# A change to a kernel

A Trainium2 kernel in raw Bass. Each change is traced through the code before it is run; then its result is given, and at the end why.

## The inputs

From the reference program:

~~~python
D_MODEL = 2048
BATCH = 1
SEQ = 256
DEPTH = 2
GRID_W = 64
CTX_LEN = 256
HEAD_DIM = 128
N_Q_HEADS = 8
N_KV_HEADS = 2
Q_PER_KV = N_Q_HEADS // N_KV_HEADS
ATTN_W = N_Q_HEADS * HEAD_DIM
KV_W = N_KV_HEADS * HEAD_DIM
Q_BLOCK = 128
ATTN_SCALE = HEAD_DIM ** -0.5
ROPE_THETA = 10000.0
AXIS_DIM = HEAD_DIM // 2
N_FREQ = AXIS_DIM // 2
CONV_CH = 1024
CONV_WIDTH = 31
CHUNK = 128
SGU_W = D_MODEL
SGU_GROUPS = 8
SGU_GW = SGU_W // SGU_GROUPS
EV_SPLITS = [KV_W, 2 * KV_W, 2 * KV_W + ATTN_W, 2 * KV_W + 2 * ATTN_W,
             2 * KV_W + 2 * ATTN_W + 2 * CONV_CH]
EV_IN = 2 * KV_W + 2 * ATTN_W + 3 * CONV_CH
EV_MIX = ATTN_W + CONV_CH
OD_IN = 3 * SGU_W
N_EVEN = (DEPTH + 1) // 2
N_ODD = DEPTH // 2
EPS = 1e-6
_first_inputs = first_inputs
_narrow_inputs = first_inputs
DEPTH_2 = 1
ATTN_HEADS = 8
ATTN_HEAD_DIM = 128
ATTN_WIDTH = ATTN_HEADS * ATTN_HEAD_DIM
SSM_WIDTH = D_MODEL // 4
SSM_GROUP = 16
SSM_GROUPS = SSM_WIDTH // SSM_GROUP
SSM_STATE = 64
DT_MIN = 1e-3
def setup_inputs(seed=0):
    out = dict(first_inputs(seed))
    for name, value in second_inputs(seed + 1).items():
        if name != "x":
            out[name + "_2"] = value
    return out
def setup_inputs(seed=0):
    import zlib
    import numpy as np
    out = dict(_drawn_inputs(seed))
    spreads = {}
    factors = {'b_ada_2': 8.0,
     'norm1_w_2': 8.0,
     'b_forget_2': 8.0,
     'q_norm_w_2': 8.0,
     'k_norm_w_2': 8.0,
     'ssm_A_re_2': 64.0,
     'ssm_A_im_2': 64.0,
     'ssm_log_dt_2': 64.0,
     'ssm_B_re_2': 64.0,
     'ssm_B_im_2': 64.0,
     'ssm_C_re_2': 64.0,
     'ssm_C_im_2': 64.0,
     'ssm_D_2': 8.0,
     'w_glu_2': 8.0,
     'b_glu_2': 8.0,
     'w_ssm_up_2': 3.148,
     'norm2_w_2': 8.0,
     'w_peer_q_2': 4.836,
     'peer_sub_keys_2': 4.858,
     'peer_u_2': 5.439,
     'peer_v_2': 4.847}
    for name, (base, spread) in spreads.items():
        noise = np.random.default_rng([zlib.crc32(name.encode()), seed]).standard_normal(out[name].shape)
        drawn = base * np.exp(spread * noise) if base else spread * noise
        out[name] = __import__('jax').numpy.asarray(drawn.astype(out[name].dtype))
    for name, factor in factors.items():
        out[name] = (out[name] * factor).astype(out[name].dtype)
    return out
~~~

## The kernel

This version passes the check below. Parts that the changes do not touch are left out, as marked.

~~~python
from contextlib import ExitStack
import concourse.bass as bass
from concourse import mybir
from concourse.alu_op_type import AluOpType as ALU
import numpy as np
F32 = mybir.dt.float32
U32 = mybir.dt.uint32
ACT = mybir.ActivationFunctionType
AX = mybir.AxisListType.X
P = 128
TOK = 256
D = 2048
DT = D // P
EPS = 1e-6
CHUNK = 2048
SLOTS = 4
HEADS = 8
HD = 128
# ... lines 19 to 35 left out
LATE_FROM = 104
FREED = 32
# ... lines 38 to 43 stand in the diff
HALF = D // 2
NEG = -1e30
# ... lines 46 to 59 left out
CHUNK0, UNIT0 = {}, {}
_c = _u = 0
for _n, _k, _g in STREAM:
    CHUNK0[_n], UNIT0[_n] = _c, _u
# ... lines 64 to 74 left out
COLUMNS_ON_PE = [1, 4, 6, 9, 12, 14]
# ... lines 76 to 90 left out
    stream, first = MIDDLE[name]
    return UNIT0[stream] + first
def middle_chunk(name):
    stream, first = MIDDLE[name]
# ... lines 95 to 173 left out
def build(nc, xT, ctxT, consts, conds, conds_by_row, vecs, weights, first, ada, keysT, wsT, bs, peer_u, v_rows, v_blocks, out):
    x_kept = nc.dram_tensor("x_kept", (P, 2 * D), F32).ap()
    with ExitStack() as ctx:
# ... lines 177 to 183 left out
        proj = sb("proj", [P, 48, TOK])
        ring = sb("ring", [P, SLOTS, CHUNK])
        ring_at = nc.sbuf_base - 4 * SLOTS * CHUNK
# ... lines 187 to 192 stand in the diff
        mods = sb("mods", [P, 14 * 16])
        gs = sb("gs", [P, 16])
        gs2 = sb("gs2", [P, 16])
        rstd = sb("rstd", [P, TOK])
        small = sb("small", [P, 192])
        powers = sb("powers", [P, 8, 2, 16])
        seeds = sb("seeds", [P, 2, 16, 16])
# ... lines 200 to 205 stand in the diff
        B7 = ctx.enter_context(nc.psum_tensor("B7", [P, 512], F32))
        O = [B6, B7]
# ... lines 208 to 210 left out
        def V(name):
            a, w = VEC[name]
            return vec[:, a:a + w]
        def mod(name):
            return mods[:, 16 * MOD[name]:16 * MOD[name] + 16]
        def flat(ap):
            return ap.rearrange("p a b -> p (a b)")
# ... lines 218 to 221 left out
        ident, ones = C("ident"), C("ones")
# ... lines 223 to 238 left out
        eps = small[:, 8:9]
        var2 = att[:, 1536:1792]
        cum, bias_left = att[0:16, 1024:1280], att[0:16, 1280:1536]
        f_min, f_exp_row = att[0:16, 1536:1792], att[0:16, 1792:2048]
        part_sums, f_parts = att[:, 1792:2048], att[:, 1024:1280]
# ... lines 244 to 252 left out
        middle_in = {"od": (h, half_sums), "gates": (h, gate_sums), "gates_late": (h, gate_sums),
                     "od_out": (proj[:, 16:32, :], sums_at(0)), "w_out": (proj[:, 0:16, :], sums_at(16))}
        late_squares = flat(proj[:, 32:48, :])
        def weight_sums(name, i):
# ... lines 257 to 262 stand in the diff
        v_tok = [flat(proj[:, 8 * tk:8 * tk + 8, :]) for tk in range(2)]
        v_sums, v_mean, v_std = small[:, 176:184], small[:, 184:186], small[:, 186:188]
# ... lines 265 to 301 left out
        w_in = [sem(f"w_in{s}") for s in range(SLOTS)]
        ada_in = [sem(f"ada_in{s}") for s in range(FIRST_SLOTS)]
        unit_done, unit_evac = sem("unit_done"), sem("unit_evac")
# ... lines 305 to 307 left out
        sum_in, sum_done, std_ready = sem("sum_in"), sem("sum_done"), sem("std_ready")
        folded, var_in = sem("folded"), sem("var_in")
        group_sums, group_sums_kept = sem("group_sums"), sem("group_sums_kept")
        h_scaled, h_ready, hc_ready = sem("h_scaled"), sem("h_ready"), sem("hc_ready")
# ... lines 312 to 328 left out
        g3_done, g3_ready = sem("g3_done"), sem("g3_ready")
# ... lines 330 to 349 left out
        def _(sp):
# ... lines 351 to 390 left out
            for i, (part, tk) in enumerate(((0, 0), (1, 0), (1, 1), (0, 1))):
                sp.wait_ge(out_ready, i + 1)
                sp.dma_start(out[tk * P:(tk + 1) * P, part * HALF:(part + 1) * HALF],
                             x_tok[:, tk * D + part * HALF:tk * D + (part + 1) * HALF]).then_inc(stored, 16)
            sp.wait_ge(stored, 64)
        @block.gpsimd
        def _(pool):
            pool.wait_ge(x_in[0], 16)
            halves = C("halves").unsqueeze(1).unsqueeze(3).to_broadcast([P, 16, 2, 16])
            def expand(dst, name):
                columns = V(name).rearrange("p (a c) -> p a c", a=16)
                return nc.gpsimd.tensor_tensor(dst.rearrange("p (a h c) -> p a h c", a=16, h=2),
                                               columns.unsqueeze(2).to_broadcast([P, 16, 2, 16]), halves, ALU.mult)
# ... lines 404 to 414 stand in the diff
                if n == ADA0 + 16 * 7 + SLOTS:
                    expand_b()
# ... lines 417 to 419 left out
                elif n >= FIRST_SLOTS:
                    t, part = (n - FIRST_SLOTS) // 2, n % 2
                    if t in COLUMNS_ON_PE:
                        pool.wait_ge(group_sums, COLUMNS_ON_PE.index(t) + 1)
# ... lines 424 to 427 left out
                if n == FIRST_SLOTS - 2:
                    pool.wait_ge(sum_done, 1)
                pool.dma_start(ada_at(n), ada[n]).then_inc(ada_in[ada_slot(n)], 16)
            pool.wait_ge(ada_used, ADA_USED0 + 16 * len(ADA))
            for n in range(2 * NSLOT):
# ... lines 433 to 435 left out
                if before is None and n >= EARLY:
                    pool.wait_ge(unit_done, NUNIT - SLOTS + 1 + RING_ROWS.index(ROW_SLOT[n]))
# ... lines 438 to 456 left out
        def _(pe):
            unit_bank = lambda u: G[u % 2]
# ... lines 459 to 469 left out
            def dense(name, rhss, k=DT, first=0, count=None, fresh=None, coming=None, bank_free=False):
                per = len(rhss)
                n = dict((a, b) for a, b, _ in STREAM)[name]
                count = n if count is None else count
                c0, u0 = CHUNK0[name] + first, UNIT0[name] + first * per
                def chunk(j, i):
                    c = c0 + j
                    pe.wait_ge(w_in[c % SLOTS], 16 * (c // SLOTS + 1) + 16 * i)
                    for e in range(per):
                        u = u0 + j * per + e
                        if u >= 2 and not bank_free:
                            pe.wait_ge(unit_evac, u - 1 + i * SLOTS * per)
                        unit(c % SLOTS, e * k * P if per * k == DT else 0, k, rhss[e], u, unit_bank(u),
                             fresh if j == 0 and e == 0 else None, coming if j == 0 and e == 0 else None)
                whole = count // SLOTS
                if whole >= 2 and u0 >= 2 and (SLOTS * per) % 2 == 0:
                    with pe.Fori(0, whole) as i:
                        for j in range(SLOTS):
                            chunk(j, i)
                    for j in range(whole * SLOTS, count):
                        chunk(j, 0)
                else:
                    for j in range(count):
                        chunk(j, 0)
            def last_unit(name, rhs, sums_within):
                c, u = CHUNK0[name] + DT - 1, UNIT0[name] + DT - 1
                pe.wait_ge(w_in[c % SLOTS], 16 * (c // SLOTS + 1))
                pe.wait_ge(unit_evac, u - 1)
                for t in range(DT):
                    if t == DT // 2:
                        sums_within()
# ... lines 501 to 518 stand in the diff
                    if t % (at_a_time or n) == 0:
                        sums[0] += 1
                        pe.wait_ge(sum_in, sums[0])
                    mm = nc.tensor.matmul(bank[:, 0:TOK], lhsT=ones, rhs=src[:, t * TOK:(t + 1) * TOK],
                                          start=(t == 0), stop=(t == n - 1))
                mm.then_inc(sum_done, 1)
            def sum_piece(t, n, added, squares):
                sums[0] += 1
                pe.wait_ge(sum_in, sums[0])
                if n == 4:
                    at = t * P if added is att else t * TOK
                    return nc.tensor.matmul(B7[:, 0:TOK], lhsT=ones, rhs=added[:, at:at + TOK], start=(t == 0), stop=False)
                for e in range(t, t + n):
# ... lines 532 to 546 stand in the diff
                    c = e % 4
                    mm = nc.tensor.matmul(B6[32 * c:32 * c + 32, 0:TOK], lhsT=gs2[:, e:e + 1].to_broadcast([P, 32]),
                                          rhs=late_squares[:, e * TOK:(e + 1) * TOK],
# ... lines 550 to 557 stand in the diff
                pe.wait_ge(head_sq, heads_n[0])
                for i in range(2):
# ... lines 560 to 696 left out
            def ez_and_mean():
                ez(6)
                pe.wait_ge(unit_evac, UNIT0["ez"] + 7)
                feature_sum(flat(proj[:, 8:16, :]), CONV_T, bank=G[1])
            def ez_after_mean():
                pe.wait_ge(sum_in, sums[0] + 1)
                ez(8)
            def zb_and_variance():
                zb(2)
                pe.wait_ge(unit_evac, UNIT0["ez"] + 9)
                feature_sum(flat(proj[:, 16:24, :]), CONV_T, bank=G[1])
            def zb_after_variance():
                pe.wait_ge(std_ready, 3)
                zb(3)
            attention(0, 4, lambda hh: proj[:, hh, :], lambda hh: kv_keys[:, hh // 4, :],
                      lambda hh, kt: vtok[:, kt * 256 + (hh // 4) * P:kt * 256 + (hh // 4 + 1) * P],
                      sq[:, 2048:3072], False,
                      {0: lambda: ez(4, 2), 1: ez_and_mean, 2: lambda: ez(7), 3: ez_after_mean, 4: zb_and_variance,
# ... lines 715 to 721 stand in the diff
                w11, _, w21, w22 = [ring[:, c % SLOTS, 512 * j:512 * (j + 1)] for j in range(4)]
                t1, t2, t3, t4 = weight_sums(name, i)
                products = ((rhs[:, k, 0:P], w11), (rhs[:, 8 + k, 0:P], w21), (s2[:, k, :], t2), (s3[:, k, :], t3),
                            (s1[:, k, :], t1), (s4[:, k, :], w22), (rhs[:, 8 + k, P:2 * P], t4))
                pe.wait_ge(w_in[c % SLOTS], 16 * (c // SLOTS + 1))
# ... lines 727 to 734 left out
                mm.then_inc(unit_done, 1)
            def middle_by_sevens(name):
                rhs, sums = middle_in[name]
                stream, first = MIDDLE[name]
                u = middle_unit(name)
                for k in range(8):
                    waits = {}
                    if k == 0:
                        waits = {2: ((halves_made, HALVES_MADE[name]),), 6: ((unit_evac, u),)}
                        if name == "gates_late":
                            waits[0] = ((unit_evac, u - 2),)
                    by_sevens(name, rhs, sums, middle_banks[name], middle_chunk(name) + k, k, k, waits)
# ... lines 747 to 749 left out
                for f in range(8):
                    for tk in range(2):
                        mm = nc.tensor.transpose(M[:, f * TOK + tk * P:f * TOK + (tk + 1) * P],
# ... lines 753 to 763 stand in the diff
                for k in range(8):
                    i = 8 * part + k
# ... lines 766 to 768 left out
                    elif k == 0:
                        waits = {6: ((unit_evac, UNIT0["wv"]),)}
                    by_sevens("wv", h, half_sums, seven_banks, CHUNK0["wv"] + i, i, k, waits)
# ... lines 772 to 800 left out
            middle_by_sevens("od_out")
            residual_sums(0)
            dense("od_out", [proj[:, 16:32, :]], first=14, count=1)
# ... lines 804 to 812 stand in the diff
                                      start=(t < 4), stop=(t >= DT - 4))
            mm.then_inc(group_sums, 1)
            def fold_forget():
                pe.wait_ge(group_sums_kept, len(COLUMNS_ON_PE) + 2)
                nc.tensor.matmul(B7[0:16, TOK:2 * TOK], lhsT=C("fold"), rhs=f_parts, start=True, stop=True).then_inc(folded, 1)
# ... lines 818 to 881 left out
            pe.wait_ge(unit_evac, UNIT0["v2"] + 8)
# ... lines 883 to 896 left out
            dense("gates", [h], first=22, count=2)
            dense("w_out", [proj[:, 0:16, :]], first=0, count=4,
# ... lines 899 to 912 stand in the diff
                if n >= 2:
                    pe.wait_ge(ht_copied, n - 1)
# ... lines 915 to 918 left out
            def key_scores(r):
                if r == 0:
                    pe.wait_ge(keys_in, 16)
                pe.wait_ge(unit_evac, UNIT0["peer_q"] + r + 1)
                if r >= 2:
                    pe.wait_ge(sc_copied, r - 1)
                for half in range(2):
# ... lines 926 to 936 stand in the diff
                if r > 2:
                    key_scores(r - 1)
# ... lines 939 to 947 left out
            def turn_coefs(tk):
                pe.wait_ge(coef_ready, tk + 1)
                nc.tensor.transpose(turned_coefs[tk], dots[:, 1, tk, :], ident).then_inc(turned, 1)
# ... lines 951 to 1044 left out
        def _(act):
            def leave(u, dst, func, i=0, per=0, scale=1.0, bias=0.0):
                act.wait_ge(unit_done, u + 1 + i)
                nc.scalar.activation(dst, G[u % 2][:, 0:TOK], func, bias=bias, scale=scale).then_inc(unit_evac, 1)
            def leave_many(u0, tile0, n, func):
                if n >= 8:
                    with act.Fori(0, n // 4) as i:
                        for j in range(4):
                            leave(u0 + j, flat(proj[:, :, :])[:, bass.ds((tile0 + j) * TOK + i * (4 * TOK), TOK)], func, i=4 * i)
                else:
                    for j in range(n):
                        leave(u0 + j, proj[:, tile0 + j, :], func)
            def leave_gated(u0, gate, tiles_=range(DT)):
                for n in tiles_:
                    leave(u0 + n, h[:, n, :], ACT.Identity, scale=gate[:, n:n + 1])
            def leave_middle(name, dst, func, gate=None):
                act.wait_ge(mid_turned, TURNED[name])
                first = MIDDLE[name][1]
                for f in range(first, first + 8):
                    nc.scalar.activation(dst[:, f, :], M[:, (f - first) * TOK:(f - first + 1) * TOK], func,
                                         scale=1.0 if gate is None else gate[:, f:f + 1]).then_inc(unit_evac, 1)
# ... lines 1066 to 1072 stand in the diff
                act.wait_ge(sum_done, sums[0])
                nc.scalar.activation(rstd[:, :], bank[:, 0:TOK], ACT.Sqrt, bias=eps, scale=1.0 / n).then_inc(std_ready, 1)
# ... lines 1075 to 1081 stand in the diff
                            act.wait_ge(shift_done, tiles_on_dve_before(t) + 1)
                    nc.scalar.activation(h[:, t, :], h[:, t, :], ACT.Identity, bias=shift[:, t:t + 1],
                                         scale=gs[:, t:t + 1]).then_inc(h_ready, 1)
                    if t in after:
                        after[t]()
# ... lines 1087 to 1092 stand in the diff
                act.wait_ge(head_sums, hn[0])
                used = slice(0, 16 * n)
                nc.scalar.activation(head_rows[used, row, :], (B6 if row else M)[used, 0:TOK], ACT.Sqrt,
                                     bias=eps[used, :], scale=1.0 / HD).then_inc(head_std, 1)
            def softmax_steps(base, nk, pt, scale, between={}):
                w = nk * P
                def exps(hh):
# ... lines 1100 to 1102 left out
                    for qt in range(2):
                        src = M[:, qt * w:(qt + 1) * w] if nk == 4 else att[:, qt * w:(qt + 1) * w]
                        nc.scalar.activation(att[:, qt * w:(qt + 1) * w], src, ACT.Exp, bias=small[:, 2 + qt:3 + qt],
                                                 scale=scale, accum_out=small[:, 4 + qt:5 + qt]).then_inc(exp_done, 1)
                exps(0)
                for hh in range(HEADS):
# ... lines 1109 to 1111 left out
                    nc.scalar.activation(pt, M[:, 1024:1024 + nk * 256], ACT.Copy).then_inc(pt_copied, 1)
# ... lines 1113 to 1149 left out
            def modulate_ctx(first):
                for t in range(first, first + 8):
                    nc.scalar.activation(hc[:, t, :], hc[:, t, :], ACT.Identity, bias=mod("shift0c")[:, t:t + 1],
                                         scale=small[:, 176 + t:177 + t]).then_inc(hc_ready, 1)
# ... lines 1154 to 1175 left out
            nc.scalar.activation(sq[:, 3072:4096], M[:, 1024:2048], ACT.Copy).then_inc(v_ready, 1)
            def ez(first, count=1):
                leave_many(UNIT0["ez"] + first, 25 + first, count, ACT.Silu)
            def conv_silu():
                act.wait_ge(conv_normed, 1)
                for t in range(CONV_T):
                    nc.scalar.activation(proj[:, 8 + t, :], proj[:, 8 + t, :], ACT.Silu, bias=V("ln_b")[:, t:t + 1],
                                         scale=V("ln_g")[:, t:t + 1]).then_inc(conv_act, 1)
# ... lines 1184 to 1192 left out
                          {0: lambda: ez(4, 2), 1: lambda: ez(6), 2: lambda: ez(7), 3: lambda: ez(8), 4: zb_and_std,
                           5: lambda: zb(3), 6: zb_and_conv, 7: lambda: zb(5, 3)})
# ... lines 1195 to 1205 stand in the diff
            leave_many(u + 12, 28, 4, ACT.Gelu_apprx_tanh)
            for part in range(2):
                for n, (tk, half) in enumerate(((0, 0), (1, 1), (0, 1), (1, 0))):
                    act.wait_ge(v_block, 4 * part + n + 1)
                    if part == 1 and n == 0:
                        act.sem_inc(unit_evac, 7)
                    elif n == 3:
                        act.sem_inc(unit_evac, 8 - 7 * part)
# ... lines 1214 to 1217 left out
            leave_many(UNIT0["oz"], 32, 2, ACT.Silu)
            act.wait_ge(v_var_in, 1)
            nc.scalar.activation(v_std, v_std, ACT.Sqrt, bias=eps, scale=1.0 / D).then_inc(v_std_out, 1)
            leave_many(UNIT0["oz"] + 2, 34, 12, ACT.Silu)
# ... lines 1222 to 1235 stand in the diff
                act.wait_ge(ssm_bt, 1)
                nc.scalar.activation(sq[:, 0:1024], M[:, 0:1024], ACT.Copy).then_inc(ssm_btc, 1)
# ... lines 1238 to 1249 left out
            def values_by_token(part, banks):
                act.wait_ge(unit_done, UNIT0["v2"] + 4 * part + 4)
                for tk in range(2):
                    at = 20 + 4 * tk + 2 * part
                    nc.scalar.activation(flat(proj[:, at:at + 2, :]), banks[tk][:, 0:512], ACT.Copy).then_inc(unit_evac, 2)
# ... lines 1255 to 1272 left out
            act.wait_ge(unit_evac, UNIT0["attn_up"])
# ... lines 1274 to 1280 left out
            act.wait_ge(unit_done, UNIT0["gates"])
            leave_many(UNIT0["gates"], 0, 2, ACT.Sigmoid)
            leave_middle("gates", proj[:, :, :], ACT.Sigmoid)
            leave_many(UNIT0["gates"] + 10, 10, 2, ACT.Sigmoid)
            leave_middle("gates_late", proj[:, :, :], ACT.Sigmoid)
# ... lines 1286 to 1291 stand in the diff
            def keep_scores(r):
                act.wait_ge(sc_done, r + 1)
                for tk in range(2):
                    ins = nc.scalar.activation(scores[tk][:, r * P:(r + 1) * P], O[r % 2][:, tk * P:(tk + 1) * P], ACT.Copy)
                ins.then_inc(sc_copied, 1)
            def to_tokens(dst, n):
                act.wait_ge(ht_done, n + 1)
                b = n % 4
# ... lines 1300 to 1308 stand in the diff
                leave(UNIT0["peer_q"] + r, proj[:, r, :], ACT.Copy)
                if r > 2:
# ... lines 1311 to 1318 left out
            def keep_picks(tk):
                act.wait_ge(turned, 2 * tk + 1)
                nc.scalar.activation(kept[:, tk * 256:(tk + 1) * 256], turned_picks[tk], ACT.Copy).then_inc(turned_kept, 1)
# ... lines 1322 to 1325 left out
            def keep_coefs(tk):
                act.wait_ge(turned, 2 * tk + 2)
                nc.scalar.activation(kept_coef[:, tk * P:(tk + 1) * P], turned_coefs[tk], ACT.Copy).then_inc(turned_kept, 1)
            def one_hots(g):
# ... lines 1330 to 1332 left out
                for s in range(2):
                    for k in range(4):
                        ins = nc.scalar.activation(both[:, s, k * P:(k + 1) * P], C("iota_keys"), ACT.Abs,
                                                   bias=kept_idx(s, 4 * g + k), scale=-1.0)
# ... lines 1337 to 1341 left out
                for k in range(4):
                    ins = nc.scalar.activation(both[:, 0, k * P:(k + 1) * P], both[:, 0, k * P:(k + 1) * P], ACT.Copy,
                                               scale=kept_coef[:, 4 * g + k:4 * g + k + 1])
# ... lines 1345 to 1387 left out
            def weigh_hot(g):
                act.wait_ge(hot_marked, g + 1)
                far = hot[1][:, g % 2, 0, :]
                for k in range(4):
                    n = P + 4 * g + k
                    ins = nc.scalar.activation(far[:, k * P:(k + 1) * P], far[:, k * P:(k + 1) * P], ACT.Copy,
                                               scale=kept_coef[:, n:n + 1])
# ... lines 1395 to 1409 left out
        def _(dve):
            V_ = nc.vector
            counts = {}
            def step(ins, on=None):
                s, key = (dve_step, "step") if on is None else (on, on.name)
                counts[key] = counts.get(key, 0) + 1
                ins.then_inc(s, 1)
                dve.wait_ge(s, counts[key])
            tt = V_.tensor_tensor
            sums = {"sum": 0, "std": 0}
# ... lines 1420 to 1451 left out
            def mods_from(g):
                dve.wait_ge(ada_used, ADA_USED0 + 16 * (g + 1))
            def norm_weight(dst, norm, scale):
                step(V_.scalar_tensor_tensor(out=dst, in0=scale, scalar=1.0, in1=norm, op0=ALU.add, op1=ALU.mult))
# ... lines 1456 to 1615 left out
            for k in range(4):
                dve.wait_ge(x_in[k], 16)
                four = flat(x[:, 4 * k:4 * k + 4, :])
                squares = sq[:, 4 * k * TOK:4 * (k + 1) * TOK]
# ... lines 1620 to 1702 left out
            dve.sem_inc(sum_in, 1)
# ... lines 1704 to 1718 left out
            dve.wait_ge(unit_evac, UNIT0["zb"] + 4)
            step(tt(conv[:, 0:6, :], conv[:, 0:6, :], proj[:, 32:38, :], ALU.mult), on=mix_ready)
            ada_part(1, 5, 4)
            dve.wait_ge(unit_evac, UNIT0["zb"] + 6)
            step(tt(conv[:, 6:8, :], conv[:, 6:8, :], proj[:, 38:40, :], ALU.mult), on=mix_ready)
            def add_residual(name, k, added=None, kept=sq):
                t, n = PIECES[k]
                dve.wait_ge(unit_evac, UNIT0[name] + t + n)
                xs, squares = flat(x[:, t:t + n, :]), kept[:, t * TOK:(t + n) * TOK]
                step(tt(xs, xs, flat(h[:, t:t + n, :]), ALU.add))
                step(tt(squares, xs, xs, ALU.mult), on=None if n == 4 else sum_in)
                if n == 4:
                    add_tiles(squares if added is None else added[:, 512 * k:512 * k + 512], squares, 4)
# ... lines 1732 to 1741 stand in the diff
                step(tt(s1, h21, h22, ALU.add), on=halves_made)
                step(tt(s2, s1, h11, ALU.subtract), on=halves_made)
                step(tt(s3, h11, h21, ALU.subtract), on=halves_made)
                step(tt(s4, h12, s2, ALU.subtract), on=halves_made)
            def sum_weights(name, i):
# ... lines 1747 to 1749 left out
                dve.wait_ge(w_in[c % SLOTS], 16 * (c // SLOTS + 1))
                if i >= 2:
                    dve.wait_ge(unit_done, u - 1)
# ... lines 1753 to 1756 left out
            def join_middle(name):
# ... lines 1758 to 1773 left out
                dve.wait_ge(unit_done, middle_unit(name) + 8)
                step(tt(c21, c21, p4, ALU.add), on=halves_made)
            ada_part(1, 9, 6)
            add_residual("ev_out", 0)
            ada_part(1, 15, 1)
# ... lines 1779 to 1791 stand in the diff
            for i in range(8):
                sum_weights("od", i)
# ... lines 1794 to 1797 left out
            def leave_sevens(part):
# ... lines 1799 to 1818 left out
                dve.wait_ge(unit_done, UNIT0["wv"] + 8 * part + 8)
# ... lines 1820 to 1897 left out
            dve.wait_ge(sum_done, 6)
            step(V_.tensor_scalar(var2, B7[:, 0:TOK], EPS / D, EPS * EPS, ALU.mult, ALU.add))
            dve.wait_ge(folded, len(COLUMNS_ON_PE) + 1)
            step(V_.scalar_tensor_tensor(out=var2, in0=B6[:, TOK:2 * TOK], scalar=1.0 / D, in1=var2, op0=ALU.mult, op1=ALU.add), on=var_in)
            sums["std"] += 1
# ... lines 1903 to 1908 stand in the diff
                times(tmp4, c, d)
                step(tt(dst, dst, tmp4, op), on=on)
            dve.wait_ge(folded, len(COLUMNS_ON_PE) + 2)
# ... lines 1912 to 1981 left out
            for i in range(8):
                sum_weights("gates_late", i)
                if i == 2:
                    dve.wait_ge(unit_evac, gates + 10)
# ... lines 1986 to 1993 left out
            dve.wait_ge(unit_evac, gates + 12)
            step(tt(part(8, 4), part(8, 4), part(28, 4), ALU.mult))
            dve.wait_ge(unit_evac, gates + 20)
# ... lines 1997 to 2001 left out
            dve.wait_ge(unit_evac, gates + 24)
# ... lines 2003 to 2007 left out
            for i in range(8):
# ... lines 2009 to 2011 left out
                elif i == 3:
                    add_residual("w_out", 0, kept=late_squares)
                elif i > 1:
# ... lines 2015 to 2032 stand in the diff
            tvp = [tile(36), rstd[:, :]]
# ... lines 2034 to 2208 left out
    first = early.reshape(DT, P, FIRST * P)
# ... lines 2210 to 2223 left out
        if any(w is m for m in (u_, od_out_, w_out_)):
# ... lines 2225 to 2277 left out
~~~

## The check

Each version is built for the chip and then run in the instruction-level simulator with its race detector on. The run must end, and the outputs must be finite and agree with the reference within bounds. A version can fail by a data race, a semaphore race, a deadlock, NaN or inf, wrong values, a read of memory that it has not written, or a refusal by the build. The simulator fills memory that was never written with NaN and refuses most reads of bytes that still belong to an earlier tile.

## Change 1, to the kernel above

~~~diff
--- before.py
+++ after.py
@@ -38,6 +38,8 @@
 V_ON_PE = [4 + 5 * i for i in range(8)]
 EARLY_DENSE = {8: 0, 12: 1, 16: 2, 20: 3, 24: 4, 28: 5, 25: 6, 29: 7}
 PAIRS = P // 2
+BESIDE = 260
+BORDER = {"od": 1, "w_in": 2, "peer_q": 3}
 BSLOTS = 3
 FIRST_OUT = NSLOT + 48
 DENSE_OUT = 2 * NSLOT - 8
@@ -187,6 +189,7 @@
         aring = sb("aring", [P, SLOTS, CHUNK])
         acc = sb("acc", [P, 2, CHUNK])
         sq = sb("sq", [P, DT * TOK])
+        sq_at = nc.sbuf_base - 4 * DT * TOK
         att = sb("att", [P, CONV_T * PADW])
         cst = sb("cst", [P, NCONST])
         vec = sb("vec", [P, D])
@@ -200,6 +203,7 @@
         dots = sb("dots", [P, 2, 2, P])
         head_rows = dots[:, :, :, :].rearrange("p a b c -> p a (b c)")
         mix = [nc.alloc_sbuf_tensor_at(f"mix{k}", [P, P // FREED, P, FREED], F32, offset=at) for k, at in enumerate((x_at, ring_at))]
+        across = nc.alloc_sbuf_tensor_at("across", [P, DT, BESIDE], F32, offset=sq_at)
         M = ctx.enter_context(nc.psum_tensor("M", [P, 2048], F32))
         G = [ctx.enter_context(nc.psum_tensor(f"G{i}", [P, 512], F32)) for i in range(2)]
         B6 = ctx.enter_context(nc.psum_tensor("B6", [P, 512], F32))
@@ -257,6 +261,11 @@
             if name in ("gates", "gates_late"):
                 return gate_weight_sums[i % 2]
             return [sq[:, (i % 2) * D + 512 * k:(i % 2) * D + 512 * (k + 1)] for k in range(4)]
+        unnormed = {"od": flat(proj[:, :, :])[:, 48 * TOK - DT * BESIDE:].rearrange("p (t c) -> p t c", t=DT),
+                    "w_in": across, "peer_q": across}
+        unnormed_bank = {"od": [M[:, 0:512], M[:, 512:1024]], "w_in": [M[:, 0:512], M[:, 512:1024]], "peer_q": G}
+        shift_products = small[:, 188:190]
+        pieces_in = {}
         spare_bank = G[1 - UNIT0["oz"] % 2]
         seven_banks = [M[:, 512 * i:512 * (i + 1)] for i in range(4)] + [B6[:, :], B7[:, :], spare_bank[:, :]]
         middle_banks = {name: seven_banks[0:6] + [G[1 - middle_unit(name) % 2][:, :]] for name in MIDDLE}
@@ -404,11 +413,11 @@
             def expand_b():
                 pool.wait_ge(consts_in, 32)
                 pool.wait_ge(tables_ready, 1)
-                pool.wait_ge(sum_done, 6)
+                pool.wait_ge(unit_done, UNIT0["w_in"] + 2)
                 expand(att[:, 0:512], "B_re")
                 expand(att[:, 512:1024], "B_im").then_inc(ssm_bc, 1)
             def expand_c():
-                pool.wait_ge(h_scaled, 10)
+                pool.wait_ge(h_scaled, 14)
                 expand(sq[:, 1024:1536], "C_re")
                 expand(sq[:, 1536:2048], "C_im").then_inc(ssm_c, 1)
             for n in range(ADA0 + 16 * len(ADA)):
@@ -501,18 +510,29 @@
                     mm = nc.tensor.matmul(unit_bank(u)[:, 0:TOK], lhsT=ring[:, c % SLOTS, t * P:(t + 1) * P],
                                           rhs=rhs[:, t, :], start=(t == 0), stop=(t == DT - 1))
                 mm.then_inc(unit_done, 1)
-            def two_fresh_units(name, fresh):
-                c0, u0 = CHUNK0[name], UNIT0[name]
+            def two_units_unnormed(name, within):
+                c0, u0, xs, banks = CHUNK0[name], UNIT0[name], unnormed[name], unnormed_bank[name]
                 for j in range(2):
                     pe.wait_ge(w_in[(c0 + j) % SLOTS], 16 * ((c0 + j) // SLOTS + 1))
-                    pe.wait_ge(unit_evac, u0 + j - 1)
-                for t in range(DT):
-                    pe.wait_ge(h_ready, 16 * fresh + t + 1)
+                for i in range(DT + 2):
+                    if i in within:
+                        within[i]()
                     for j in range(2):
-                        mm = nc.tensor.matmul(unit_bank(u0 + j)[:, 0:TOK], lhsT=ring[:, (c0 + j) % SLOTS, t * P:(t + 1) * P],
-                                              rhs=h[:, t, :], start=(t == 0), stop=(t == DT - 1))
-                        if t == DT - 1:
-                            mm.then_inc(unit_done, 1)
+                        t = i - 2 * j
+                        if t == 0:
+                            pe.wait_ge(unit_evac, u0 + j - 1)
+                        if 0 <= t < DT:
+                            if j == 0:
+                                pe.wait_ge(h_ready, 32 * BORDER[name] - 16 + t + 1)
+                            mm = nc.tensor.matmul(banks[j if name != "peer_q" else (u0 + j) % 2][:, 0:TOK + 1],
+                                                  lhsT=ring[:, (c0 + j) % SLOTS, t * P:(t + 1) * P],
+                                                  rhs=xs[:, t, 0:TOK + 1], start=(t == 0), stop=(t == DT - 1))
+                            if t == DT - 1:
+                                mm.then_inc(unit_done, 1)
+            def units_normed(name):
+                pe.wait_ge(unit_evac, UNIT0[name])
+                dense(name, [h], first=2, count=2, fresh=2 * BORDER[name], bank_free=True)
+                pe.wait_ge(unit_evac, UNIT0[name] + 2)
             sums = [0]
             def feature_sum(src, n, at_a_time=None, bank=B7):
                 for t in range(n):
@@ -532,15 +552,17 @@
                     mm = nc.tensor.matmul(B7[:, 0:TOK], lhsT=ones, rhs=squares[:, e * TOK:(e + 1) * TOK], start=False,
                                           stop=(e == DT - 1))
                 return mm
-            def residual_sum(squares, *pieces):
+            def residual_sum(name, squares, *pieces):
                 for k in pieces:
                     t, n = PIECES[k]
                     mm = sum_piece(t, n, squares, squares)
+                    pieces_in[name, k] = sums[0]
                     if k == len(PIECES) - 1:
                         mm.then_inc(sum_done, 1)
             def residual_sums(k):
                 t, n = PIECES[k]
                 mm = sum_piece(t, n, att, late_squares)
+                pieces_in["od_out", k] = sums[0]
                 if k == len(PIECES) - 1:
                     mm.then_inc(sum_done, 1)
                 for e in range(t, t + n):
@@ -550,8 +572,9 @@
                                           start=(e < 4), stop=(e >= DT - 4))
                 if k == len(PIECES) - 1:
                     mm.then_inc(group_sums, 1)
-                    pe.wait_ge(group_sums_kept, len(COLUMNS_ON_PE) + 1)
-                    nc.tensor.matmul(B6[:, TOK:2 * TOK], lhsT=ones, rhs=part_sums, start=True, stop=True).then_inc(folded, 1)
+            def fold_sums():
+                pe.wait_ge(group_sums_kept, len(COLUMNS_ON_PE) + 1)
+                nc.tensor.matmul(B6[:, TOK:2 * TOK], lhsT=ones, rhs=part_sums, start=True, stop=True).then_inc(folded, 1)
             heads_n = [0, 0]
             def head_sum(n, squares=head_sq_at, row=0):
                 heads_n[0] += 1
@@ -715,7 +738,7 @@
                        5: zb_after_variance, 6: lambda: zb(4), 7: lambda: zb(5, 3)})
             dense("ev_out", [proj], first=0, count=4, coming=[(mix_ready, 1, range(0, 14)), (mix_ready, 2, range(14, 16))])
             dense("ev_out", [proj], first=4, count=10)
-            residual_sum(sq, 0, 1)
+            residual_sum("ev_out", sq, 0, 1)
             dense("ev_out", [proj], first=14, count=1)
             def by_sevens(name, rhs, sums, banks, c, i, k, n_waits):
                 s1, s2, s3, s4 = sums
@@ -753,11 +776,10 @@
                                                  out[2 * tk + f // 4][:, f % 4 * P:(f % 4 + 1) * P], ident)
                 mm.then_inc(mid_turned, 1)
                 dense(stream, [rhs], first=first + 9, count=1, bank_free=True)
-            residual_sum(sq, 2)
-            last_unit("ev_out", proj, lambda: residual_sum(sq, 3))
-            residual_sum(sq, 4)
-            two_fresh_units("od", 1)
-            dense("od", [h], first=2, count=2)
+            residual_sum("ev_out", sq, 2)
+            last_unit("ev_out", proj, lambda: residual_sum("ev_out", sq, 3))
+            two_units_unnormed("od", {3: lambda: residual_sum("ev_out", sq, 4)})
+            units_normed("od")
             middle_by_sevens("od")
             dense("od", [h], first=14, count=2)
             def values_by_sevens(part):
@@ -804,9 +826,8 @@
             residual_sums(1)
             residual_sums(2)
             last_unit("od_out", proj[:, 16:32, :], lambda: residual_sums(3))
-            residual_sums(4)
-            two_fresh_units("w_in", 2)
-            dense("w_in", [h], first=2, count=2)
+            two_units_unnormed("w_in", {3: lambda: residual_sums(4), 6: fold_sums})
+            units_normed("w_in")
             for t in range(DT):
                 c, at = t % 4, VEC["w_f"][0] + 16 * t
                 mm = nc.tensor.matmul(B7[32 * c:32 * c + 32, 0:TOK], lhsT=vec[:, at:at + 32], rhs=h[:, t, :],
@@ -899,14 +920,16 @@
                   coming=[(merged, 1, [0, 1, 2, 3, 4, 5, 6, 7, 12, 13, 14, 15]), (merged, 2, range(8, 12))])
             middle_by_sevens("w_out")
             dense("w_out", [proj[:, 0:16, :]], first=14, count=1)
-            residual_sum(late_squares, 0, 1, 2)
-            last_unit("w_out", proj[:, 0:16, :], lambda: residual_sum(late_squares, 3))
-            residual_sum(late_squares, 4)
+            residual_sum("w_out", late_squares, 0, 1, 2)
+            last_unit("w_out", proj[:, 0:16, :], lambda: residual_sum("w_out", late_squares, 3))
+            two_units_unnormed("peer_q", {3: lambda: residual_sum("w_out", late_squares, 4)})
+            def spread_gate(first):
+                for t in range(first, first + 8):
+                    mm = nc.tensor.matmul(M[:, t * P:(t + 1) * P], lhsT=mod("gate3")[:, t:t + 1].to_broadcast([P, P]),
+                                          rhs=ident, start=True, stop=True)
+                return mm
             pe.wait_ge(ada_used, ADA_USED0 + 16 * len(ADA))
-            for t in range(DT):
-                mm = nc.tensor.matmul(M[:, t * P:(t + 1) * P], lhsT=mod("gate3")[:, t:t + 1].to_broadcast([P, P]), rhs=ident,
-                                      start=True, stop=True)
-            mm.then_inc(g3_done, 1)
+            spread_gate(0)
             def turn_to_tokens(src, n):
                 b = n % 4
                 half = (b % 2) * 1024
@@ -926,11 +949,12 @@
                     mm = nc.tensor.matmul(O[r % 2][:, half * P:(half + 1) * P], lhsT=proj[:, r, half * P:(half + 1) * P],
                                           rhs=keys[:, r * P:(r + 1) * P], start=True, stop=True)
                 mm.then_inc(sc_done, 1)
-            two_fresh_units("peer_q", 3)
+            key_scores(0)
+            key_scores(1)
+            spread_gate(8).then_inc(g3_done, 1)
+            pe.wait_ge(h_ready, 32 * BORDER["peer_q"] + DT)
             pe.wait_ge(g3_ready, 1)
             turn_to_tokens(h, 0)
-            key_scores(0)
-            key_scores(1)
             turn_to_tokens(h, 1)
             for r in range(2, 16):
                 dense("peer_q", [h], first=r, count=1)
@@ -1066,7 +1090,7 @@
             def leave_gated_middle(name, gate):
                 leave_gated(UNIT0[name], gate, range(4))
                 leave_middle(name, h, ACT.Identity, gate)
-                leave_gated(UNIT0[name], gate, range(12, DT))
+                leave_gated(UNIT0[name], gate, [12])
             sums = [0]
             def std(n, count=1, bank=B7):
                 sums[0] += count
@@ -1075,7 +1099,7 @@
             def modulate(nth, shift, after={}):
                 for t in range(DT):
                     if nth:
-                        act.wait_ge(h_scaled, 5 * (nth - 1) + (t > 0) + t // 4 + 1)
+                        act.wait_ge(h_scaled, 7 * (nth - 1) + (t > 0) + t // 4 + 1)
                     else:
                         act.wait_ge(first_scaled, t + 1)
                         if t not in COLUMNS_ON_PE:
@@ -1087,6 +1111,28 @@
                     if not nth and t + 1 in COLUMNS_ON_PE:
                         act.wait_ge(group_sums, COLUMNS_ON_PE.index(t + 1) + 1)
                         nc.scalar.activation(column_sums, B7[:, 0:TOK], ACT.Copy).then_inc(group_sums_kept, 1)
+            def scale_unnormed(name, behind, k, shift, tiles_):
+                act.wait_ge(sum_in, pieces_in[behind, k])
+                nc.scalar.activation(unnormed[name][:, tiles_[0]:tiles_[-1] + 1, TOK], shift[:, tiles_[0]:tiles_[-1] + 1], ACT.Copy)
+                for t in tiles_:
+                    nc.scalar.activation(unnormed[name][:, t, 0:TOK], x[:, t, :], ACT.Copy,
+                                         scale=gs[:, t:t + 1]).then_inc(h_ready, 1)
+                if 14 in tiles_:
+                    nc.scalar.activation(small[:, 10:11], eps, ACT.Sqrt)
+            def leave_unnormed(name, tile0, func):
+                for j in range(2):
+                    act.wait_ge(h_scaled, 7 * (BORDER[name] - 1) + 5 + j + 1)
+                    nc.scalar.activation(proj[:, tile0 + j, :], proj[:, tile0 + j, :], func,
+                                         bias=shift_products[:, j:j + 1]).then_inc(unit_evac, 1)
+            def leave_last(name, behind, gate, shift):
+                u = UNIT0[behind]
+                scale_unnormed(name, behind, 2, shift, range(0, 4))
+                leave_gated(u, gate, [13])
+                scale_unnormed(name, behind, 2, shift, range(4, 12))
+                leave_gated(u, gate, [14])
+                scale_unnormed(name, behind, 3, shift, range(12, 15))
+                leave_gated(u, gate, [15])
+                scale_unnormed(name, behind, 4, shift, [15])
             hn = [0]
             def head_stds(n, row=0):
                 hn[0] += 1
@@ -1195,11 +1241,13 @@
             act.dma_start(att[:, 0:1024], wsT).then_inc(spatial_in, 16)
             act.dma_start(att[:, 1024:2048], bs.partition_broadcast(P)).then_inc(spatial_in, 16)
             act.wait_ge(ada_used, ADA_USED0 + 16)
-            leave_gated(UNIT0["ev_out"], mod("gate0"))
+            leave_gated(UNIT0["ev_out"], mod("gate0"), range(13))
+            leave_last("od", "ev_out", mod("gate0"), mod("shift1"))
             std(D)
             modulate(1, mod("shift1"))
             u = UNIT0["od"]
-            leave_many(u, 16, 4, ACT.Gelu_apprx_tanh)
+            leave_unnormed("od", 16, ACT.Gelu_apprx_tanh)
+            leave_many(u + 2, 18, 2, ACT.Gelu_apprx_tanh)
             act.wait_ge(trig_in, 1)
             nc.scalar.activation(small[:, 64:96], small[:, 64:96], ACT.Sin).then_inc(trig_out, 1)
             leave_middle("od", proj[:, 16:32, :], ACT.Gelu_apprx_tanh)
@@ -1222,14 +1270,16 @@
             leave_many(UNIT0["oz"] + 14, 46, 2, ACT.Silu)
             act.wait_ge(ada_used, ADA_USED0 + 64)
             leave_gated_middle("od_out", mod("gate1"))
+            leave_last("w_in", "od_out", mod("gate1"), mod("shift2"))
             act.wait_ge(group_sums, len(COLUMNS_ON_PE) + 1)
             nc.scalar.activation(part_sums, B6[:, 0:TOK], ACT.Copy, scale=1.0 / 32).then_inc(group_sums_kept, 1)
             act.wait_ge(var_in, 1)
             nc.scalar.activation(var2, var2, ACT.Sqrt).then_inc(std_ready, 1)
             modulate(2, mod("shift2"))
+            leave_unnormed("w_in", 0, ACT.Identity)
             std(D)
             u = UNIT0["w_in"]
-            leave_many(u, 0, 4, ACT.Copy)
+            leave_many(u + 2, 2, 2, ACT.Copy)
             act.wait_ge(group_sums, len(COLUMNS_ON_PE) + 2)
             nc.scalar.activation(f_parts, B7[:, 0:TOK], ACT.Copy).then_inc(group_sums_kept, 1)
             def copy_b():
@@ -1286,6 +1336,7 @@
             leave_many(UNIT0["gates"] + 20, 24, 4, ACT.Sigmoid)
             act.wait_ge(ada_used, ADA_USED0 + 112)
             leave_gated_middle("w_out", mod("gate2"))
+            leave_last("peer_q", "w_out", mod("gate2"), mod("shift3"))
             act.dma_start(keys, keysT).then_inc(keys_in, 16)
             std(D)
             modulate(3, mod("shift3"))
@@ -1300,9 +1351,11 @@
                 half = (b % 2) * 1024
                 nc.scalar.activation(dst[:, (b // 2) * D + half:(b // 2) * D + half + 1024], M[:, half:half + 1024],
                                      ACT.Copy).then_inc(ht_copied, 1)
-            leave_many(UNIT0["peer_q"], 0, 2, ACT.Copy)
+            leave_unnormed("peer_q", 0, ACT.Identity)
             keep_scores(0)
             keep_scores(1)
+            act.wait_ge(g3_done, 1)
+            nc.scalar.activation(att[:, 0:D], M[:, :], ACT.Copy).then_inc(g3_ready, 1)
             to_tokens(sq, 0)
             to_tokens(sq, 1)
             for r in range(2, 16):
@@ -1732,10 +1785,16 @@
             def scaled_into_h(by):
                 for t, n in ((0, 1), (1, 3), (4, 4), (8, 4), (12, 4)):
                     step(tt(h[:, t:t + n, :], x[:, t:t + n, :], over_tiles(by, n), ALU.mult), on=h_scaled)
-            def normed_into_h(norm, scale):
-                norm_weight(gs[:, :], norm, scale)
+            def scale_units(name, tile0, by):
+                for j in range(2):
+                    dve.wait_ge(unit_done, UNIT0[name] + j + 1)
+                    bank = unnormed_bank[name][j if name != "peer_q" else (UNIT0[name] + j) % 2]
+                    step(V_.tensor_copy(shift_products[:, j:j + 1], bank[:, TOK:TOK + 1]))
+                    step(tt(proj[:, tile0 + j, :], bank[:, 0:TOK], by, ALU.mult), on=h_scaled)
+            def normed_into_h(name, tile0):
                 root()
                 scaled_into_h(rstd[:, :])
+                scale_units(name, tile0, rstd[:, :])
             def sum_halves(src, sums):
                 h11, h12, h21, h22 = src[:, 0:8, 0:P], src[:, 8:16, 0:P], src[:, 0:8, P:2 * P], src[:, 8:16, P:2 * P]
                 s1, s2, s3, s4 = sums
@@ -1779,13 +1838,14 @@
             ada_part(2, 0, 7)
             add_residual("ev_out", 1)
             ada_part(2, 7, 9)
+            mods_from(1)
+            mods_from(2)
+            norm_weight(gs[:, :], V("norm_g1"), mod("scale1"))
             add_residual("ev_out", 2)
             add_residual("ev_out", 3)
             add_residual("ev_out", 4)
-            mods_from(1)
-            mods_from(2)
-            normed_into_h(V("norm_g1"), mod("scale1"))
-            dve.wait_ge(h_ready, 2 * DT)
+            normed_into_h("od", 16)
+            dve.wait_ge(h_ready, 3 * DT)
             sum_halves(h, half_sums)
             state_tables()
             ada_part(3, 0, 2)
@@ -1903,6 +1963,7 @@
             dve.wait_ge(std_ready, sums["std"])
             step(V_.reciprocal(var2, var2))
             scaled_into_h(var2)
+            scale_units("w_in", 0, var2)
             root()
             def cross(dst, a, b, c, d, op, on=None):
                 times(dst, a, b)
@@ -2015,18 +2076,17 @@
                     ada_tiles(1)
             join_middle("w_out")
             ada_tiles(4)
+            mods_from(7)
+            mods_from(8)
+            norm_weight(gs[:, :], V("norm2_w"), mod("scale3"))
             add_residual("w_out", 1, kept=late_squares)
             add_residual("w_out", 2, kept=late_squares)
             ada_tiles(1)
             add_residual("w_out", 3, kept=late_squares)
             for left in late_tiles:
                 ada_part(*left, 1)
-            mods_from(7)
-            mods_from(8)
             add_residual("w_out", 4, kept=late_squares)
-            normed_into_h(V("norm2_w"), mod("scale3"))
-            dve.wait_ge(g3_done, 1)
-            step(V_.tensor_copy(att[:, 0:D], M[:, :]), on=g3_ready)
+            normed_into_h("peer_q", 0)
             tile = lambda n: flat(proj[:, n:n + 1, :])
             sv = [tile(32 + k).rearrange("p (r k) -> p r k", r=16) for k in range(2)]
             si = [tile(34 + k).bitcast(U32) for k in range(2)]
~~~

### Trace

**Step 1. Inventory, in diff order.**
- New `BESIDE = 260` and `BORDER` (od 1, w_in 2, peer_q 3).
- `sq_at` and `across`: a [P,16,260] fp32 alias laid at the start of `sq`.
- `unnormed`, `unnormed_bank` (M banks 0 and 1, or G), `shift_products` = small[188:190], and `pieces_in`.
- Pool: `expand_b` now waits on `unit_done`, `expand_c` on `h_scaled` 14.
- PE: `two_fresh_units` becomes `two_units_unnormed` (257 columns) plus `units_normed`. The residual sums record `pieces_in`, and `fold_sums` is split out.
- PE call sites for od, w_in and peer_q; `spread_gate` in two halves; `key_scores(0)` and `(1)` moved earlier.
- ACT: `leave_gated_middle` stops at tile 12. `modulate` counts by 7. New `scale_unnormed`, `leave_unnormed`, `leave_last`. The g3 copy moves here from DVE.
- DVE: `scale_units`; earlier `norm_weight`; `h_ready` wait of 3*DT.

**Step 2. Extent of `across`.** It takes 16*260*4 = 16640 bytes against 16384 for `sq`, so row 15 reaches 256 bytes into `att`, which is allocated next. The columns used end at 15*260+257 = 4157, that is att[0:61]. Does anything live there for w_in? The od_out sum of piece 0 reads att from column 0. Row 15 is written only after `sum_in` for piece 4. That follows unit 15's evacuation, and PE issues unit 15 after `residual_sums(0)`, with matmuls completing in order. `expand_b` writes att[0:512] only after `unit_done` UNIT0["w_in"]+2, past the last read of row 15. For peer_q the g3 copy into att waits for `g3_done`, which also comes after those units.

**Step 3. `h_ready` and `h_scaled` counts.** `h_ready`: first modulate 16; od unnormed to 32, modulate to 48; w_in 64 and 80; peer_q 96 and 112. `32*BORDER-16+t+1` gives 17, 49 and 81 for t = 0, as needed. `fresh=2*BORDER` gives bases 32 and 64, assuming the unprinted `unit` multiplies by 16 as the removed code did. The DVE wait 3*DT = 48 is the end of od's modulate. `h_scaled`: 5+2 per norm. modulate at t = 0, 1, 4, 8, 12 waits for 1, 2, 3, 4, 5 and `leave_unnormed` for 6 and 7. The numbers agree. The new PE wait `32 * BORDER["peer_q"] + DT` = 112 is the end of peer_q's modulate; other `h_ready` waits, if any, are in lines left out.

**Step 4. Does the tail of ev_out deadlock?** ACT: leave 0–12, then scale tiles 0–3 after piece 2 (needs 12 evacuations), leave 13, scale 4–11, leave 14, scale 12–14 after piece 3 (15 evacuations), leave 15, scale 15. PE issues `last_unit` with sum 3 inside it, which needs leave 14 only. The two new units wait for evacuation u0-1, then u0 at i = 2, then piece 4 at i = 3. ACT waits on no later PE work. `pieces_in` is filled in the PE body, which stands before the ACT body. `fold_sums` at i = 6 needs `part_sums`, which ACT writes after `leave_last` and `group_sums`; `group_sums` is raised at i = 3. No cycle appears.

**Step 5. M and G banks.** 257 fp32 columns fit a 2 KiB bank. od and w_in use M banks 0 and 1. `middle_by_sevens("od")` starts on M bank 0 with no wait of its own. It is covered by `pe.wait_ge(unit_evac, UNIT0[name] + 2)`: those increments come from `leave_unnormed`, which waited for DVE's reads of M. G for units 2 and 3 is covered by the wait on UNIT0[name], so `bank_free=True` is sound. For peer_q, G[(u0+j)%2] waits for u0+j-1, the right previous occupant.

**Step 6. B7 around w_in.** The removed waits need a list. Old `dense("w_in", [h], first=2, count=2)` waited for `unit_evac` u0+1 and u0+2. In the old ACT order `modulate(2)`, `std(D)`, `leave_many(u, 0, 4, ...)`, those evacuations came after `std(D)`. So the old waits also placed PE behind `std(D)`'s read of B7.

The new ACT order is `modulate(2, ...)`, `leave_unnormed("w_in", 0, ACT.Identity)`, `std(D)`, `leave_many(u + 2, ...)`. `std` has `bank=B7` by default and issues `nc.scalar.activation(rstd[:, :], bank[:, 0:TOK], ACT.Sqrt, ...)`. Its input, the feature sum of squares, is in B7[:, 0:TOK].

New PE order: units 0 and 1, `units_normed("w_in")`, then directly `nc.tensor.matmul(B7[32 * c:32 * c + 32, 0:TOK], lhsT=vec[...], rhs=h[:, t, :], start=(t < 4), ...)`. The first four of these overwrite all four quadrants of B7's first 256 columns.

Is PE held behind the `std(D)` read? Its last wait is `unit_evac` >= u0+2. The count is u0 after od_out; `leave_unnormed` adds exactly 2, reaching u0+2, and both increments precede `std(D)` on ACT. Units 2 and 3 wait on `h_ready`, from modulate, also before `std(D)`. No wait on `std_ready`, `rstd` or evacuation u0+3 stands between. The forget loop is contiguous in the diff, with no hidden wait.

**Step 7. Could another path order it?** DVE's `root()` follows `scale_units` and waits for `std_ready`, but PE waits on nothing DVE does after that before the loop. Queue order on ACT says nothing to PE. The increment that PE's last wait counts fires when the ACT instruction directly before `std(D)` completes, so it says nothing of `std(D)`'s read. The Trainium skill's PSUM page states that a TensorE write and a ScalarE read on one bank and quadrant at once raise a collision, with wrong read data, and that the hardware does not arbitrate. This suspicion stays open to the end: it is an unordered write after read.

**Step 8. Does od or peer_q share it?** In both, `std(D)` stands before `modulate`, so `h_ready` orders it before later B7 writes. For peer_q, `key_scores(1)` writes B7 after evacuation u0+2, hence after `modulate(3)` and `std`. Only w_in is exposed.

**Step 9. Remaining places.** `norm_weight` on `gs` moves before piece 2's `sum_in`, so ACT's scale is ordered after it. `spread_gate(0)` writes M after w_out's middle was evacuated. The g3 copy on ACT follows `g3_done`, and `turn_to_tokens` waits on `g3_ready`, so M is safe. DVE takes one PSUM input per instruction in `scale_units`. No refusal is seen.

**Step 10. Weighing.** The one fault found is B7 in w_in: PE's forget matmuls against ACT's `std(D)` read, unordered on every schedule. It may also spoil `rstd`, but the race detector should meet the unordered pair first. The forecast is a data race on PSUM bank B7.

Verdict before the run: it fails with a data race (chance of passing: 7 in 100).

### Result

The version failed with a data race.

~~~text
PsumBankConflict: PSUM bank conflict (core 0): PE WRITE(B7) and the earlier Activation READ(B7) both use PSUM bank 7, partitions 0-31, and nothing orders them: the earlier instruction is Activation instruction #292 and engine PE is only synchronized with Activation instructions through #291.
Prior Instruction I-10993 : ACT Activation wait:S[sum_done]>=6 out=[dt.float32@rstd_set:[[256, 128], [1, 256]]] in=[dt.float32@B7_set:[[512, 128], [1, 256]], dt.float32@small_set+8:[[192, 128], [1, 1]], 0.00048828125, 0] func=ActivationFunctionType.Sqrt  update:S[std_ready]++1
Current Instruction I-5453 :  PE Matmult wait:S[unit_evac]>=132 out=[dt.float32@B7_set:[[512, 32], [1, 256]]] in=[dt.float32@h_set:[[4096, 128], [1, 256]], dt.float32@vec_set+1661:[[2048, 128], [1, 32]]] start_tensor_calc=True stop_tensor_calc=False tile_size=(128, 32) tile_position=(0, 0) 
~~~

## Trying a fix

Step 6 found this fault. The PE Matmult waiting for `unit_evac` >= 132 is the first forget matmul. The unordered reader, Activation #292, is `std(D)`, waiting for `sum_done` >= 6. PE is synchronized only through #291, the last instruction of `leave_unnormed`, so `std(D)` belongs before it.

~~~diff
--- before.py
+++ after.py
@@ -1277,6 +1277,6 @@
             nc.scalar.activation(var2, var2, ACT.Sqrt).then_inc(std_ready, 1)
             modulate(2, mod("shift2"))
+            std(D)
             leave_unnormed("w_in", 0, ACT.Identity)
-            std(D)
             u = UNIT0["w_in"]
             leave_many(u + 2, 2, 2, ACT.Copy)
~~~

Both evacuations that PE counts in `UNIT0["w_in"] + 2` now follow the B7 read on Activation, so the forget matmuls are ordered behind it. No count changes, and `std(D)` needs only `sum_done` 6, already reached, so no cycle arises. DVE has passed its wait for the preceding `std_ready` before `modulate(2, ...)` can run. The remaining risk is a later fault around peer_q or in left-out readers of `att`, which this stop may have hidden. Chance of passing: 80 in 100.

The patched version passed the check.

The run confirms that `std(D)` placed before `leave_unnormed` closes the race; the patched version was not run on a chip. The patch cures the fault: no wait is added, and the change stays whole. The two evacuations, and PE behind them, now come after the Sqrt. A `std_ready` wait on PE just before the forget loop is another place to mend, its count resting partly on left-out lines.

## Why change 1 failed

The rule is the PSUM page's in the Trainium skill: a TensorE write and a ScalarE read on one bank and quadrant need a semaphore between them, at whatever columns they fall. Before the change `leave_many(u, 0, 4, ACT.Copy)` came after `std(D)`, and `dense("w_in", [h], first=2, count=2)` waited for its first two evacuations, so the read was finished. The page says that the hardware does not arbitrate and that colliding reads mostly get wrong data, so a chip would be harmed if the two overlapped.

The trace in hindsight. Step 6 decided it: it listed the waits that went with the removed dense call and found that evacuation u0+2 precedes `std(D)`. The patched version keeps the rest of the change, and in the simulator the places that steps 2 to 5, 8 and 9 cleared (the `across` overhang into `att`, the counts by 7, the tail order, `bank_free`, B7 in od and peer_q, the g3 move) raised no fault; that pass alone does not settle them for the chip. Step 3 rested on the left-out body of `unit` for the factor 16.

To carry over. When a change moves an evacuation ahead of another read on the same engine, recheck every wait that counted that evacuation: it may have been the only thing ordering a later PSUM write behind the other read.
